# A change to a kernel

A Trainium2 kernel in raw Bass. Each change is traced through the code before it is run; then its result is given, and at the end why.

## The inputs

From the reference program:

~~~python
D_MODEL = 1024
BATCH = 1
SEQ = 512
DEPTH = 2
A_HEADS = 6
A_KDIM = 128
A_VDIM = 64
A_CHUNK = 64
B_HEADS = 6
B_HDIM = 64
B_BLOCK = 128
C_GROUPS = ((128, 1), (512, 4), (2048, 16))
C_HEADS_PER_GROUP = 4
C_HEADS = C_HEADS_PER_GROUP * len(C_GROUPS)
C_HDIM = 64
C_BLOCK = 128
D_FF = 2816
N_BRANCH = 3
N_NORMS = 6
EPS = 1e-6
NEG_BIG = -1e30
TINY = 1e-30
A_QK = A_HEADS * A_KDIM
A_V = A_HEADS * A_VDIM
B_W = B_HEADS * B_HDIM
C_W = C_HEADS * C_HDIM
C_OUT = C_HEADS_PER_GROUP * C_HDIM
IN_COLS = 2 * A_QK + 2 * A_V + 3 * B_W + 3 * C_W + N_BRANCH * D_MODEL
kernel_name = 'hybrid_hgrn2_stickbreak_dilated_macaron'
_drawn_inputs = setup_inputs
def setup_inputs(seed: int = 0) -> dict:
    key = jax.random.key(seed)
    ks = jax.random.split(key, 18)
    nrm = jax.random.normal
    f32 = jnp.float32
    return {
        'x': nrm(ks[0], (BATCH, SEQ, D_MODEL), f32),
        'c': nrm(ks[1], (BATCH, D_MODEL), f32),
        'w_ada': nrm(ks[2], (DEPTH, D_MODEL, 9 * D_MODEL), f32) * (0.5 * D_MODEL ** -0.5),
        'b_ada': nrm(ks[3], (DEPTH, 9 * D_MODEL), f32) * 0.01,
        'norm_g': 1.0 + 0.05 * nrm(ks[4], (DEPTH, N_NORMS, D_MODEL), f32),
        'ffn1_w_in': nrm(ks[5], (DEPTH, D_MODEL, 2 * D_FF), f32) * D_MODEL ** -0.5,
        'ffn1_w_out': nrm(ks[6], (DEPTH, D_FF, D_MODEL), f32) * D_FF ** -0.5,
        'w_in': nrm(ks[7], (DEPTH, D_MODEL, IN_COLS), f32) * D_MODEL ** -0.5,
        'hgrn_lb_logits': nrm(ks[8], (DEPTH, A_QK), f32),
        'hgrn_norm_g': 1.0 + 0.05 * nrm(ks[9], (DEPTH, A_VDIM), f32),
        'w_branch_a': nrm(ks[10], (DEPTH, A_V, D_MODEL), f32) * A_V ** -0.5,
        'w_branch_b': nrm(ks[11], (DEPTH, B_W, D_MODEL), f32) * B_W ** -0.5,
        'w_branch_c': nrm(ks[12], (DEPTH, C_OUT, D_MODEL), f32) * C_OUT ** -0.5,
        'w_out': nrm(ks[13], (DEPTH, D_MODEL, D_MODEL), f32) * D_MODEL ** -0.5,
        'ffn2_w_in': nrm(ks[14], (DEPTH, D_MODEL, 2 * D_FF), f32) * D_MODEL ** -0.5,
        'ffn2_w_out': nrm(ks[15], (DEPTH, D_FF, D_MODEL), f32) * D_FF ** -0.5,
    }
def setup_inputs(seed=0):
    import zlib
    import numpy as np
    out = dict(_drawn_inputs(seed))
    spreads = {}
    factors = {'b_ada': 2.873, 'hgrn_lb_logits': 4.549, 'hgrn_norm_g': 4.134}
    for name, (base, spread) in spreads.items():
        noise = np.random.default_rng([zlib.crc32(name.encode()), seed]).standard_normal(out[name].shape)
        drawn = base * np.exp(spread * noise) if base else spread * noise
        out[name] = jnp.asarray(drawn.astype(out[name].dtype))
    for name, factor in factors.items():
        out[name] = (out[name] * factor).astype(out[name].dtype)
    return out
~~~

## The kernel

This version passes the check below. Parts that the changes do not touch are left out, as marked.

~~~python
import math
from contextlib import ExitStack
import numpy as np
import concourse.bass as bass
from concourse import mybir
F32 = mybir.dt.float32
F32R = mybir.dt.float32r
U8 = mybir.dt.uint8
ALU = mybir.AluOpType
ACT = mybir.ActivationFunctionType
AX = mybir.AxisListType
P = 128
D = 1024
SEQ = 512
DEPTH = 2
KT = D // P
TT = SEQ // P
# ... lines 18 to 23 left out
B_HEADS, HD = 6, 64
C_HEADS, C_SLOTS = 12, 4
A_LEVELS = 7
QSCALE = HD ** -0.5
LN_LIFT = 2.0 ** 40
FI, FO = FT, FT // 2
COL_AQ, COL_AF, COL_AI, COL_AG = 0, 768, 1536, 1920
COL_BQ, COL_BK, COL_BV = 2304, 2688, 3072
COL_CQ, COL_CK, COL_CV = 3456, 4224, 4992
# ... lines 33 to 39 stand in the diff
MIX = []
ITEM_HEAD, ITEM_TOKEN = [], []
for _h in range(A_HEADS):
    ITEM_HEAD.append(len(MIX))
    ITEM_TOKEN.append(len(MIX) + (2 if _h == 0 else 1))
    MIX.append(("a", COL_AQ + P * _h, COL_AF + P * _h))
    if _h == 0:
        MIX.append(("b", COL_BQ, COL_BK))
    MIX.append(_TOKENS[_h])
    if _h in GATE_HEADS:
        MIX += _gate(GATE_HEADS.index(_h))
ITEM_B = len(MIX)
# ... lines 52 to 60 stand in the diff
ITEM_GATE = [m for m, x in enumerate(MIX) if x[0] == "gate"]
PAIR_KINDS = ("a", "b", "c")
TOKEN_KINDS = ("av", "ag", "bv", "cv")
TURNED_KINDS = ("avt", "agt", "bvt", "cvt")
PREPARE_AT, HEAD_AT = {}, {}
for _h in range(A_HEADS):
    _n = ITEM_HEAD[_h + 1] - ITEM_TOKEN[_h]
    for _k in range(8):
        PREPARE_AT[(ITEM_TOKEN[_h] + _n * _k // 8, _n * _k % 8)] = (_h, _k)
        HEAD_AT[(ITEM_HEAD[_h + 1], _k)] = (_h, _k)
NM = len(MIX)
# ... lines 72 to 77 left out
NG = G_FO2 + FO
assert NG % 2 == 0
def group_columns(g):
    if G_MIX <= g < G_BR and MIX[g - G_MIX][0] not in PAIR_KINDS:
        return KT * MIX[g - G_MIX][2]
    return 2048
TILE0 = [0]
for kind, _, _ in MIX:
    TILE0.append(TILE0[-1] + (TT if kind in TOKEN_KINDS else 1 if kind in ("avt", "agt", "bvt") else 2))
NTILES = TILE0[-1]
TURN_OF = {}
for m, (kind, _, _) in enumerate(MIX):
    if kind in TURNED_KINDS:
# ... lines 91 to 96 stand in the diff
Y_ENDS = 9
PARTS = 4
def used_count(g):
    return sum(x not in HALVED for x in range(g + 1))
def loads_of(g):
    return 3 if G_BR <= g < G_WO else 2
def loads_until(g):
    return sum(loads_of(x) for x in range(g % 2, g + 1, 2))
# ... lines 105 to 133 left out
        at, n = CONST[name]
# ... lines 135 to 161 left out
def body(nc, ctx, t, out):
    slopes = alibi_slopes(C_HEADS)
    base = (nc.sbuf_base + 31) // 32 * 32
    at = [base]
# ... lines 166 to 181 left out
    CC = sb("CC", [P, KT])
# ... lines 183 to 193 left out
    def const(name):
        a, n = CONST[name]
        return CT[:, a:a + n]
    ident, ones = const("ident"), const("ones")
    GH = sb("GH", [P, FT, SEQ], F32R, phase)
    GL = sb("GL", [P, FT, SEQ], F32R, phase + FT * 2048)
    at[0] = phase + 2 * FT * 2048
# ... lines 201 to 208 left out
    XP = sb("XP", [P, TT, D], F32, X_AT + 16384)
    SQJ = sb("SQJ", [P, TT, D], F32, X_AT + 32768)
    DG = AW[0]
    SS = sb("SS", [P, TT], F32, phase + 66048)
    FACC = [AACC[0], sb("AACC1", [P, SEQ], F32, phase + 69632)]
    U = sb("U", [P, KT, SEQ], F32, phase)
    YSQ = sb("YSQ", [P, KT, SEQ], F32, phase)
# ... lines 216 to 221 left out
    NR1 = sb("NR1", [P, SEQ], F32, phase + 77824)
# ... lines 223 to 234 left out
    AV = sb("AV", [P, TT, A_HEADS * A_V], F32, r1 + 12288)
    GN = sb("GN", [P, TT, A_HEADS * A_V], F32, r1 + 18432)
# ... lines 237 to 252 left out
    BQ = [sb(f"BQ{i}", [P, SEQ], F32, r1 + o) for i, o in enumerate((67584, 69632, 61952))]
    BK = [sb(f"BK{i}", [P, SEQ], F32, r1 + o) for i, o in enumerate((71680, 73728, 64000))]
    BV = sb("BV", [P, TT, B_HEADS * HD], F32, r1 + 75776)
    BZ = [sb(f"BZ{i}", [P, 1280], F32, r1 + 24576 + 5120 * i) for i in range(2)]
    BS = [sb(f"BS{i}", [P, 1280], F32, r1 + 34816 + 5120 * i) for i in range(2)]
# ... lines 258 to 261 left out
    CV = sb("CV", [P, TT, C_HEADS, HD + 1], F32, r1)
# ... lines 263 to 275 left out
    GT = [sb(f"GT{i}", [P, SEQ], F32, o) for i, o in enumerate(gate_at)]
    VT = [sb(f"VT{i}", [P, SEQ], F32, phase + 12288 + 2048 * i) for i in range(2)]
    y_at = [2048 * i for i in range(10)] + [55296 + 2048 * i for i in range(6)]
    YH = [sb(f"YH{i}", [P, SEQ], F32R, r1 + y_at[i]) for i in range(KT)]
    YL = [sb(f"YL{i}", [P, SEQ], F32R, r1 + y_at[KT + i]) for i in range(KT)]
    MA = [sb(f"MA{i}", [P, 3, SEQ], F32, phase + 6144 * i) for i in range(2)]
    PS = ctx.enter_context(nc.psum_tensor("PS", [P, 8, 512], F32))
# ... lines 283 to 288 left out
    def at(sem, n):
        return now[0] * per_layer[sem.num] + n
# ... lines 291 to 299 left out
    res_turned, res_out, stored = sig("res_turned"), [sig(f"res_out{i}") for i in range(2)], sig("stored")
# ... lines 301 to 304 left out
    mix_const = sig("mix_const", 16)
# ... lines 306 to 308 left out
    y_done, y_copied, y_sq, y_pair = (sig(n) for n in ("y_done", "y_copied", "y_sq", "y_pair"))
    n1_mm, n1_ln, n1_r = (sig(n) for n in ("n1_mm", "n1_ln", "n1_r"))
    z_done, x_done, x_sq, x_pair = (sig(n) for n in ("z_done", "x_done", "x_sq", "x_pair"))
# ... lines 312 to 316 left out
    vt_turned, vt_out = sig("vt_turned", NTURNS), sig("vt_out", NTURNS)
# ... lines 318 to 328 left out
    b_z, b_abs, b_e, b_ln, b_sp, b_spm, b_high, b_low, b_arg, b_a, b_pv, b_out = (
        sig(n, B_HEADS) for n in ("b_z", "b_abs", "b_e", "b_ln", "b_sp", "b_spm", "b_high", "b_low", "b_arg", "b_a",
                                  "b_pv", "b_out"))
# ... lines 332 to 357 left out
    def free(g):
# ... lines 359 to 363 left out
        last = used(back + NG)
        now[0] += 1
        return last
# ... lines 367 to 376 left out
    def projected(m, i):
        return used(G_MIX + m) if i == TILE0[m + 1] - TILE0[m] - 1 else (tile_done, at(tile_done, TILE0[m] - m + i + 1))
    def taken(tile):
        return tile_out[tile % 2], at(tile_out[tile % 2], tile // 2 + 1)
# ... lines 381 to 387 stand in the diff
        return slice(HALVES[half].start + e * P, HALVES[half].start + (e + 1) * P)
    def z_at(i, h):
        return {0: (2 + 3 * (h % 2), 0), 1: (3 + 3 * (h % 2), 0), 3: (3 + 3 * (h % 2), 384), 2: (4 + 3 * (h % 2), 0)}[i]
    ZCOL = {0: 0, 1: 512, 3: 896, 2: 1024}
# ... lines 392 to 395 left out
    def level_view(ap, lev, half=None):
# ... lines 397 to 413 left out
    with nc.Block() as block:
        @block.sync
        def _(sp):
# ... lines 417 to 438 left out
        def _(pe):
            pe.wait_ge(const_in, 16)
            pe.wait_ge(c_rows_in, 32)
            pe.transpose(PS[:, 0, 0:20], ROWS[0:20, :], ident[0:20, 0:20]).then_inc(c_turned, 1)
# ... lines 443 to 474 left out
        def _(act):
# ... lines 476 to 481 left out
            for i in range(TT):
                ins = act.activation(SQJ[:, i, :], XP[:, i, :], ACT.Square, accum_out=SS[:, i:i + 1])
# ... lines 484 to 501 left out
        def _(dve):
# ... lines 503 to 512 left out
            def chunk(ch):
                for k in range(ON_DVE[ch]):
# ... lines 515 to 518 left out
                    else:
                        dve.wait_ge(first_part, sum(ON_DVE[:ch]) + k)
                        ins = dve.scalar_tensor_tensor(acc, w, CC[:, k:k + 1], acc, ALU.mult, ALU.add)
# ... lines 522 to 536 left out
            for i in range(TT):
                ins = dve.tensor_scalar(DG[:, i * P:(i + 1) * P], ident, SS[:, i:i + 1], None, ALU.mult)
# ... lines 539 to 552 left out
    with nc.Block() as block:
            @block.sync
            def _(sp):
# ... lines 556 to 561 left out
                def ffn(f, g0, name, g1, name_out):
# ... lines 563 to 578 left out
                    if f:
                        sp.wait_ge(p_log, at(p_log, 3 * A_HEADS))
                        sp.wait_ge(b_spm, at(b_spm, B_HEADS))
                        sp.wait_ge(b_arg, at(b_arg, B_HEADS))
# ... lines 583 to 601 left out
                    if f == 0:
# ... lines 603 to 605 left out
                        sp.dma_start(CT[:, c:], t["const_f"][:, c:]).then_inc(mix_const, 16)
# ... lines 607 to 612 left out
                for l in range(DEPTH):
# ... lines 614 to 619 left out
                  for m, (kind, c0, c1) in enumerate(MIX):
                      raw = RAW[(G_MIX + m) % 2]
                      if kind in PAIR_KINDS:
# ... lines 623 to 629 stand in the diff
                          load(G_MIX + m, [(v[:, k:k + 4, :], w[:, k:k + 4, c0:c0 + c1]) for k in (0, 4)])
                  for i in range(4):
                      raw = RAW[(G_BR + i) % 2][:, :].rearrange("p (k c) -> p k c", k=KT)
                      load(G_BR + i, [(raw[:, k0:k0 + n, :],
                                       of_layer(name).rearrange("o (k p) c -> p (o k) c", p=P)[:, :, 256 * i:256 * i + 256])
                                      for name, k0, n in (("w_branch_a", 0, 3), ("w_branch_b", 3, 3), ("w_branch_c", 6, 2))])
# ... lines 636 to 639 left out
                  if l + 1 < DEPTH:
# ... lines 641 to 649 left out
            def _(pe):
                def three(o, ah, al, bh, bl, start, stop, skip=False):
                    pe.matmul(o, ah, bh, start=start, stop=skip, skip_group_check=skip)
                    pe.matmul(o, ah, bl, start=False, stop=skip, skip_group_check=skip)
                    return pe.matmul(o, al, bh, start=False, stop=stop or skip, skip_group_check=skip)
# ... lines 655 to 663 stand in the diff
                    mm = pe.matmul(y_at(half, 0), ones, XSQ[q][:, 0, :], start=(q == 0), stop=True, skip_group_check=True)
                    if q == 3:
                        mm.then_inc(n2_mm, 1)
                def input_tile(p, half, k):
                    pe.wait_ge(h_low, at(h_low, 16 * p + 8 * half + k + 1))
                def first_pair(p, g0, done):
# ... lines 670 to 672 left out
                    for half in range(2):
                        cols = HALVES[half]
# ... lines 675 to 678 left out
                            order += [(k, u, i) for u in range(2) for i in range(2) for k in range(KT // 2, KT)]
                        for n, (k, u, i) in enumerate(order):
                            if (u, i) == (0, 0):
# ... lines 682 to 687 stand in the diff
                                mm.then_inc(done(i), 1)
                            if not half and p and (u, i) == (1, 1) and 3 <= k <= 5:
                                x_sum(p, 1, k - 3)
# ... lines 691 to 712 left out
                def extra():
                    pe.wait_ge(first_part, sum(ON_DVE) + KT)
# ... lines 715 to 724 left out
                def rows_product(g0, n, rh, rl, ready, b, bank_free):
                    def column(i, j, half):
                        wh, wl = (w[:, :].rearrange("p (k c) -> p k c", k=2) for w in halves_of(g0 + i))
                        cols = HALVES[half]
# ... lines 729 to 749 left out
                    last = b == 3 * DEPTH - 1
# ... lines 751 to 766 left out
                def ffn_out(f, g0, b):
                    def ready(i):
                        pe.wait_ge(g_low, at(g_low, FT * f + 2 * i + 2))
                    def bank_free(half, j):
                        if (half, j) == (1, 4):
                            pe.wait_ge(x_done, at(x_done, 8 * b))
# ... lines 773 to 777 left out
                    rows_product(g0, FO, lambda k: GH[:, k, :], lambda k: GL[:, k, :], ready, b, bank_free)
                def output(half):
# ... lines 780 to 785 stand in the diff
                def project(m, k):
                    kind, c0, c1 = MIX[m]
                    slot = (G_MIX + m) % 2
                    parts = 2 * k + 2 if kind in TOKEN_KINDS else k // 2 + 1 if c1 == P else k + 1
                    if parts <= PARTS:
                        pe.wait_ge(*lows(G_MIX + m, parts))
                    if kind in TURNED_KINDS:
                        nk = c1 // P
                        i, k0, width = k * nk // 8, k * nk % 8, SEQ
                        wh = WH[slot][:, 0:KT * c1].rearrange("p (k h c) -> p k h c", k=KT, h=nk)
                        wl = WL[slot][:, 0:KT * c1].rearrange("p (k h c) -> p k h c", k=KT, h=nk)
                    elif kind in TOKEN_KINDS:
                        i, k0, nk, width = k // 2, 4 * (k % 2), 4, c1
                        wh = WH[slot][:, 0:KT * width].rearrange("p (k c) -> p k c", k=KT)
                        wl = WL[slot][:, 0:KT * width].rearrange("p (k c) -> p k c", k=KT)
                    else:
                        i, k0, nk, width = k // 4, 2 * (k % 4), 2, SEQ
# ... lines 803 to 811 stand in the diff
                        if kind in TOKEN_KINDS:
                            tok = slice(i * P, (i + 1) * P)
# ... lines 814 to 816 left out
                    if k0 + nk == KT:
                        mm.then_inc(w_used if k == 7 else tile_done, 1)
# ... lines 819 to 826 stand in the diff
                    if k == 0:
                        pe.wait_ge(i_qk, at(i_qk, h + 1))
                        pe.wait_ge(i_s0, at(i_s0, h))
                        pe.matmul(PS[:, 4, :], ones, QB[h % 2][:, :], start=True, stop=True).then_inc(i_diag, 1)
# ... lines 831 to 837 left out
                                           QL[n % 2][:, c, :], start=True, stop=True)
                        mm.then_inc(v_mm, 1)
# ... lines 840 to 851 stand in the diff
                        mm.then_inc(i_u, 1)
                def a_output(h):
# ... lines 854 to 861 left out
                            mm = pe.matmul(o, QB[h % 2][:, c * P:(c + 1) * P], ST[h % 2][:, c - 1, :], start=False, stop=True)
                    mm.then_inc(i_o, 1)
# ... lines 864 to 869 stand in the diff
                    for i in (0, 1, 3, 2):
                        bank, col = z_at(i, h)
                        mm = pe.matmul(PS[:, bank, col:col + zw(i)], BK[h // 2][pr, i * P:(i + 1) * P],
                                       BQ[h // 2][pr, i * P:SEQ], start=(i != 3), stop=True, skip_group_check=True)
                    mm.then_inc(b_z, 1)
                def b_args(h):
# ... lines 876 to 878 left out
                    for i in range(TT):
                        bank, col = z_at(i, h)
                        pe.matmul(PS[:, bank, col:col + P], CR[:, 0, :], CR[:, 3, :], start=False, stop=True, skip_group_check=True)
                        for j in range(i, TT):
                            for part in (BH, BSL[h % 2]):
                                mm = pe.matmul(PS[:, bank, col + P * (j - i):col + zw(i)], CR[:, 1 if j == i else 2, :],
                                               part[:, ZCOL[j]:ZCOL[j] + zw(j)], start=False, stop=True, skip_group_check=True)
                    mm.then_inc(b_arg, 1)
                def b_values(h):
                    pe.wait_ge(b_a, at(b_a, h + 1))
                    for j in range(TT):
                        for i in range(j + 1):
                            a = ZCOL[i] + P * (j - i)
                            mm = pe.matmul(PS[:, 4 + 3 * (h % 2), 256 + j * HD:256 + (j + 1) * HD], BA[h % 2][:, a:a + P],
                                           BV[:, i, h * HD:(h + 1) * HD], start=(i == 0 and j == 0), stop=True,
                                           skip_group_check=True)
                    mm.then_inc(b_pv, 1)
                def c_scores(n):
                    h, t0 = units[n]
                    pair, pr = h // 2, slice((h % 2) * HD, (h % 2) * HD + HD)
                    pe.wait_ge(*taken(TILE0[ITEM_C + pair] + 1))
                    if n == 0:
                        pe.wait_ge(b_out, at(b_out, B_HEADS))
# ... lines 902 to 913 left out
                def c_values(n):
                    h, t0 = units[n]
                    if n == 0:
                        pe.wait_ge(*taken(TILE0[ITEM_C] - 1))
                        pe.wait_ge(*taken(TILE0[ITEM_C] - 2))
# ... lines 919 to 921 left out
                    for q in range(4):
                        first, last = (q % 2 == 0, q % 2 == 1) if h < C_SLOTS else (True, True)
# ... lines 924 to 937 left out
                def mixers(m, k):
# ... lines 939 to 946 left out
                    hb = 2 * (m - (ITEM_B + 2)) + k // 4
# ... lines 948 to 963 left out
                def merge():
                    pe.wait_ge(yt_low, at(yt_low, KT))
                    pe.wait_ge(*taken(NTILES - 1))
                    pe.wait_ge(*taken(NTILES - 2))
# ... lines 968 to 984 left out
                for l in range(DEPTH):
# ... lines 986 to 989 left out
                    for m in range(2, NM):
                        for k in range(8):
                            if (m, k) == (3, 0):
                                pe.wait_ge(*taken(2))
# ... lines 994 to 1003 left out
            def _(act):
# ... lines 1005 to 1017 left out
                def root(sums, logs, roots, n, o, src):
                    cols = HALVES[n % 2]
                    act.wait_ge(sums, at(sums, n + 1))
                    act.activation(NLN[:, cols], src, ACT.Ln, bias=EPSC[:, 0:1], scale=1.0 / D).then_inc(logs, 1)
# ... lines 1022 to 1028 stand in the diff
                    y = PS[:, 3:8:4, HALVES[1]]
                    act.wait_ge(y_done, at(y_done, Y_ENDS * b + 1))
                    act.activation(YSQ[:, 7, :].rearrange("p (h t) -> p h t", h=2), y, ACT.Square).then_inc(y_sq, 1)
                    act.activation(Y7[:, :].rearrange("p (h t) -> p h t", h=2), y, ACT.Copy).then_inc(y_copied, 1)
                def square_y(b, half, q):
                    act.wait_ge(y_done, at(y_done, Y_ENDS * b + 2 + 4 * half + q))
                    n = 2 if q < 3 else 1
                    act.activation(YSQ[:, 2 * q:2 * q + n, HALVES[half]],
                                   PS[:, 4 * half + q, 0:n * SEQ // 2].rearrange("p (e t) -> p e t", e=n), ACT.Square).then_inc(y_sq, 1)
                def square_x(p, half, q):
                    if p:
                        act.wait_ge(x_done, at(x_done, 8 * (p - 1) + 4 * half + q + 1))
                    act.wait_ge(n2_mm, at(n2_mm, 2 * p + half))
                    act.activation(XSQ[q][:, :, :], X[:, 2 * q:2 * q + 2, HALVES[half]], ACT.Square).then_inc(x_sq, 1)
                def input_high(p, half, j):
                    cols, c = HALVES[half], 24 * (p % 3) + j
                    act.wait_ge(u_done, at(u_done, 16 * p + 8 * half + j + 1))
                    act.activation(HH[:, j, cols], U[:, j, cols], ACT.Identity, bias=MOD[:, c:c + 1]).then_inc(h_high, 1)
# ... lines 1047 to 1050 left out
                def boundary(b, g):
                    last = b == 3 * DEPTH - 1
# ... lines 1053 to 1200 left out
                def mixers(m, k):
# ... lines 1202 to 1219 left out
                    hb = 2 * (m - (ITEM_B + 2)) + k // 4
# ... lines 1221 to 1275 left out
            def _(dve):
                def columns(l, c0, c1, before, pre_of, post_of):
# ... lines 1278 to 1281 left out
                    for s in pre_of:
                        dve.scalar_tensor_tensor(PRE[:, s, :], mod[:, s, 1, :], 1.0, gains[:, s, 0, :],
                                                 ALU.add, ALU.mult).then_inc(ada_cols, 1)
                    for s in post_of:
                        dve.scalar_tensor_tensor(POST[:, s, :], mod[:, s, 2, :], 1.0 if s == 1 else 0.5,
                                                 gains[:, s, 1, :], ALU.mult, ALU.mult).then_inc(ada_cols, 1)
                def pair_add(b, half, q):
                    cols = HALVES[half]
                    dve.wait_ge(y_sq, at(y_sq, Y_ENDS * b + 2 + 4 * half + q))
                    dve.tensor_tensor(YSQ[:, 2 * q, cols], YSQ[:, 2 * q, cols], YSQ[:, 2 * q + 1, cols], ALU.add).then_inc(y_pair, 1)
                def residual(b, half, q):
                    s, cols = b % 3, HALVES[half]
                    if q == 0:
                        dve.wait_ge(n1_r, at(n1_r, 2 * b + half + 1))
                        if s == 1 and half == 0:
                            dve.wait_ge(x_back, at(x_back, 16))
                    for e in range(2):
                        j = 2 * q + e
                        y = Y7[:, cols] if j == 7 else y_at(half, j)
                        dve.scalar_tensor_tensor(Z[q][:, e, :], y, POST[:, s, j:j + 1], NR1[:, cols],
                                                 ALU.mult, ALU.mult).then_inc(z_done, 1)
                    dve.wait_ge(z_done, at(z_done, 16 * b + 8 * half + 2 * q + 2))
                    x = X[:, 2 * q:2 * q + 2, cols]
                    dve.tensor_tensor(x, x, Z[q][:, :, :], ALU.add).then_inc(x_done, 1)
# ... lines 1306 to 1308 left out
                def input_scaled(p, half, j):
                    cols, s = HALVES[half], p % 3
                    if j == 0:
                        dve.wait_ge(n2_r, at(n2_r, 2 * p + half + 1))
                    dve.scalar_tensor_tensor(U[:, j, cols], X[:, j, cols], PRE[:, s, j:j + 1], NR2[:, cols],
                                             ALU.mult, ALU.mult).then_inc(u_done, 1)
                def input_low(p, half, j):
                    cols, c = HALVES[half], 24 * (p % 3) + j
# ... lines 1317 to 1325 stand in the diff
                            if j == KT - 1:
                                input_low(p, half, j)
                            between(j // 2)
                    if not between:
                        input_low(p, half, KT - 1)
                def boundary(b, g):
                    last = b == 3 * DEPTH - 1
                    if not last:
# ... lines 1334 to 1336 left out
                    if not last:
# ... lines 1338 to 1340 left out
                    for q in range(4):
                        residual(b, 0, q)
                        if q and not last:
                            square_pair(b + 1, 0, q - 1)
                        if q in (1, 3):
                            pair_add(b, 1, q // 2)
# ... lines 1347 to 1352 stand in the diff
                            residual(b, 1, q)
                        return
                    def second(q):
# ... lines 1356 to 1362 stand in the diff
                def output():
                    for n in (5, 7):
# ... lines 1365 to 1401 left out
                def ffn_tile(f, g0, i, u):
# ... lines 1403 to 1405 left out
                    dve.tensor_tensor(SB[u][:, :], SB[u][:, :], PS[:, 2 * u + 1, :], ALU.mult).then_inc(gated, 1)
# ... lines 1407 to 1410 left out
                def extra_piece(k):
                    acc, w = FACC[1][:, :], AWE[k // 4][:, k % 4, :]
                    if k == 0:
                        dve.wait_ge(first_in[FIRST_WAVE], 32)
                        ins = dve.tensor_scalar(acc, w, CC[:, k:k + 1], None, ALU.mult)
                    else:
                        dve.wait_ge(first_part, sum(ON_DVE) + k)
                        ins = dve.scalar_tensor_tensor(acc, w, CC[:, k:k + 1], acc, ALU.mult, ALU.add)
                    ins.then_inc(first_part, 1)
                def ada_pieces(f, i, u):
                    for k in range(4 * u, 4 * u + 4):
# ... lines 1422 to 1424 left out
                        if k == 0:
                            dve.wait_ge(ada_sum, at(ada_sum, max(ADA_BEFORE[f] + i - 1, 0)))
                            ins = dve.tensor_scalar(acc, w, CC[:, k:k + 1], None, ALU.mult)
                        else:
                            dve.wait_ge(ada_part, at(ada_part, n + KT))
                            ins = dve.scalar_tensor_tensor(acc, w, CC[:, k:k + 1], acc, ALU.mult, ALU.add)
                        ins.then_inc(ada_part, 1)
# ... lines 1432 to 1435 left out
                def take(m, i):
                    kind, c0, width = MIX[m]
# ... lines 1438 to 1441 left out
                    ps = PS[:, bank(tile), :]
                    if kind in TURNED_KINDS:
                        dst = VT[TURN_OF[tile] % 2][:, :]
                        if kind == "cvt":
                            dst, ps = dst.rearrange("p (c i) -> p c i", c=4), ps.rearrange("p (i c) -> p c i", c=4)
                        ins = dve.tensor_copy(dst, ps)
                    elif kind == "av":
                        c = c0 - COL_AI
                        ins = dve.tensor_copy(AV[:, i, c:c + width], ps[:, 0:width])
                    elif kind == "ag":
                        c = c0 - COL_AG
                        ins = dve.tensor_copy(GN[:, i, c:c + width], ps[:, 0:width])
                    elif kind == "bv":
                        c = c0 - COL_BV
                        ins = dve.tensor_copy(BV[:, i, c:c + width], ps[:, 0:width])
                    elif kind == "b":
                        p = ITEM_PAIR.index(m)
                        if p == 0:
                            dve.wait_ge(*taken(i))
                        if p == 2:
                            dve.wait_ge(i_oout, at(i_oout, A_HEADS))
                        ins = dve.tensor_scalar(BQ[p][:, :], ps, QSCALE, None, ALU.mult) if i == 0 else \
                            dve.tensor_copy(BK[p][:, :], ps)
                    elif kind == "cv":
                        gi = (c0 - COL_CV) // 256
                        ins = dve.tensor_copy(CV[:, i, 4 * gi:4 * gi + 4, 0:HD], ps[:, 0:256].rearrange("p (h d) -> p h d", d=HD))
                    elif kind == "c":
                        p = m - ITEM_C
# ... lines 1470 to 1472 left out
                        if p >= 2:
                            dst, ps = dst.rearrange("p (c i) -> p c i", c=4), ps.rearrange("p (i c) -> p c i", c=4)
                        ins = dve.tensor_scalar(dst, ps, QSCALE, None, ALU.mult) if i == 0 else dve.tensor_copy(dst, ps)
                    else:
# ... lines 1477 to 1479 left out
                        ins = dve.tensor_copy(GT[n][:, :], ps)
                    ins.then_inc(tile_out[tile % 2], 1)
                def take_turned(tile):
                    n = TURN_OF[tile]
# ... lines 1484 to 1490 stand in the diff
                    else:
                        dst, c = {"avt": (AV, COL_AI), "agt": (GN, COL_AG), "bvt": (BV, COL_BV)}[kind]
                        ins = dve.tensor_copy(dst[:, :, c0 - c:c0 - c + P], ps.rearrange("p (c d) -> p c d", c=TT))
                    ins.then_inc(vt_out, 1)
                def a_prepare(h, k):
                    if k == 0:
                        dve.wait_ge(*taken(TILE0[ITEM_HEAD[h]] + 1))
# ... lines 1498 to 1503 left out
                    if k == 3:
                        dve.wait_ge(p_sg, at(p_sg, h + 1))
                        dve.tensor_tensor(AQ[h % 2][:, :], QF[:, 0, :], W2[:, 0, :], ALU.mult).then_inc(p_q, 1)
                        dve.tensor_scalar(W1[:, 0, :], W2[:, 1, :], OML[:, h:h + 1], LBC[:, h:h + 1], ALU.mult, ALU.add).then_inc(p_f, 1)
# ... lines 1508 to 1514 left out
                    if k == 6:
                        if h == 0:
                            dve.wait_ge(mix_const, at(mix_const, 16))
# ... lines 1518 to 1523 left out
                        dve.tensor_tensor_scan(AB[h % 2][:, :], const("reset"), AB[h % 2][:, :], 0.0, ALU.mult, ALU.add).then_inc(p_log, 1)
# ... lines 1525 to 1541 left out
              PS[0:keys, 2 + n % 2, 0:256].rearrange("p (c b r) -> p c b r", c=TT, r=half)).then_inc(v_out, 1)
# ... lines 1543 to 1560 left out
               level_view(aq[:, :], k, 1), level_view(AE[n % 2][:, :], k, 1), ALU.mult).then_inc(v_scaled, 1)
                    if k == 0:
# ... lines 1563 to 1569 left out
                        dve.tensor_tensor(s[:, :, :], PS[:, 4, :].rearrange("p (c t) -> p c t", c=TT),
                                          ident.unsqueeze(1).broadcast_to([P, TT, P]), ALU.mult).then_inc(i_s0, 1)
                        dve.wait_ge(i_s0, at(i_s0, h + 1))
                    if k == 3:
                        dve.wait_ge(i_eb, at(i_eb, h + 1))
                        dve.tensor_tensor(QB[h % 2][:, :], aq[:, :], EB[:, :], ALU.mult).then_inc(i_qb, 1)
                    if k == 1:
                        dve.wait_ge(i_decay, at(i_decay, h + 1))
                        dve.tensor_tensor(KD[:, :], KD[:, :], ak[:, :], ALU.mult).then_inc(i_kd, 1)
                    if k == 6:
# ... lines 1580 to 1582 left out
                        for c in (1, 2):
                            dve.wait_ge(i_st, at(i_st, 3 * h + c))
                            dve.scalar_tensor_tensor(st[:, c, :], st[:, c - 1, :], EB[:, (c + 1) * P - 1:(c + 1) * P],
                                                     PS[:, 6, c * A_V:(c + 1) * A_V], ALU.mult, ALU.add).then_inc(i_st, 1)
# ... lines 1587 to 1592 left out
                def a_norm(k):
# ... lines 1594 to 1596 left out
                    if k == 4:
                        dve.wait_ge(i_oout, at(i_oout, A_HEADS))
                        dve.tensor_tensor(sq, oa, oa, ALU.mult).then_inc(an, 1)
# ... lines 1600 to 1602 left out
                        dve.tensor_tensor(gn, gn, NGR[:, :].unsqueeze(1).broadcast_to([P, TT * A_HEADS, A_V]), ALU.mult).then_inc(an, 1)
                    if k == 6:
                        dve.wait_ge(an_r, at(an_r, 1))
                        dve.tensor_tensor(oa, oa, ARS[:, 2, :].unsqueeze(2).broadcast_to([P, TT * A_HEADS, A_V]), ALU.mult).then_inc(an, 1)
                        dve.wait_ge(an, at(an, 4))
                        dve.tensor_tensor(oa, oa, gn, ALU.mult).then_inc(an, 1)
                def b_softplus(h):
                    dve.wait_ge(b_ln, at(b_ln, h + 1))
                    dve.wait_ge(b_arg, at(b_arg, max(h - 1, 0)))
                    s, z, o = 3 * (h % 2), BZ[h % 2], BS[h % 2]
# ... lines 1613 to 1618 stand in the diff
                def b_output(h):
                    dve.wait_ge(b_pv, at(b_pv, h + 1))
                    dve.tensor_copy(OB[:, :, h * HD:(h + 1) * HD],
                                    PS[:, 4 + 3 * (h % 2), 256:512].rearrange("p (c d) -> p c d", c=TT)).then_inc(b_out, 1)
                def c_unit(n):
                    if n < NU:
# ... lines 1625 to 1630 left out
                        if wide:
                            dist = const("del0")[:, t0 * 2 * P:(t0 + 2) * 2 * P].rearrange("p (t s) -> p t s", t=nt)
                        else:
                            dist = const("del1" if h < 8 else "del2").unsqueeze(1).broadcast_to([P, 4, P])
                        dve.scalar_tensor_tensor(cs, dist, slopes[h], PS[:, 2 + n % 2, :].rearrange("p (t s) -> p t s", t=nt),
                                                 ALU.mult, ALU.add).then_inc(c_bias, 1)
# ... lines 1637 to 1648 left out
                def combine(k):
# ... lines 1650 to 1660 left out
                    if k == 3:
# ... lines 1662 to 1676 left out
                        dve.tensor_tensor(OF[:, :, :].rearrange("p t (h d) -> p t h d", d=HD), CX[0][:, :, :, 0:HD],
                                          w[4].unsqueeze(3).broadcast_to([P, TT, C_SLOTS, HD]), ALU.mult).then_inc(cmb, 1)
                def mixers(m, k):
# ... lines 1680 to 1703 left out
                    hb = 2 * (m - (ITEM_B + 2)) + k // 4
# ... lines 1705 to 1724 left out
                for l in range(DEPTH):
# ... lines 1726 to 1750 left out
                    for j in range(KT):
# ... lines 1752 to 1757 left out
                        for n in range(3):
                            ins = dve.tensor_tensor(MA[j % 2][:, n, :], PS[:, 3 * (j % 2) + n, :], GT[8 * n + j][:, :], ALU.mult)
                        ins.then_inc(br_mul, 1)
# ... lines 1761 to 1777 left out
            def _(pool):
                def a_head(h, k):
                    if k == 0:
# ... lines 1781 to 1783 left out
                        pool.tensor_tensor(QB[h % 2][:, :], AQ[h % 2][:, :], AK[h % 2][:, :], ALU.mult).then_inc(i_qk, 1)
                def mixers(m, k):
                    if (m, k) in HEAD_AT:
                        a_head(*HEAD_AT[(m, k)])
                    if (m, k) == (2, 0):
# ... lines 1789 to 1803 stand in the diff
                for l in range(DEPTH):
                    now[0] = l
                    for m in range(2, NM):
# ... lines 1807 to 1829 left out
~~~

## The check

Each version is built for the chip and then run in the instruction-level simulator with its race detector on. The run must end, and the outputs must be finite and agree with the reference within bounds. A version can fail by a data race, a semaphore race, a deadlock, NaN or inf, wrong values, a read of memory that it has not written, or a refusal by the build. The simulator fills memory that was never written with NaN and refuses most reads of bytes that still belong to an earlier tile.

## Change 1, to the kernel above

~~~diff
--- before.py
+++ after.py
@@ -33,7 +33,7 @@
 COL_GATE = 5760
 _TOKENS = [("av", COL_AI, 256), ("avt", COL_AI + 256, 128), ("ag", COL_AG, 256), ("agt", COL_AG + 256, 128),
            ("bv", COL_BV, 256), ("bvt", COL_BV + 256, 128)]
-GATE_HEADS = (1, 2, 3, 5)
+GATE_HEADS = (0, 1, 3, 5)
 EARLY = len(GATE_HEADS)
 def _gate(i):
     return [("gate", COL_GATE + 256 * i, 256)]
@@ -52,9 +52,9 @@
 ITEM_HEAD.append(ITEM_B)
 ITEM_TOKEN.append(ITEM_B + 1)
 ITEM_C = ITEM_B + 5
-ITEM_PAIR = [1, ITEM_B, ITEM_B + 1]
-MIX += ([("b", COL_BQ + P * p, COL_BK + P * p) for p in range(1, 3)]
-        + [("cv", COL_CV, 256), ("cvt", COL_CV + 256, 256), ("cvt", COL_CV + 512, 256)]
+ITEM_PAIR = [1, ITEM_B, ITEM_B + 2]
+MIX += ([("b", COL_BQ + P, COL_BK + P), ("cv", COL_CV, 256), ("b", COL_BQ + 2 * P, COL_BK + 2 * P)]
+        + [("cvt", COL_CV + 256, 256), ("cvt", COL_CV + 512, 256)]
         + [("c", COL_CQ + P * p, COL_CK + P * p) for p in range(6)])
 for _i in range(EARLY, 12):
     MIX += _gate(_i)
@@ -91,6 +91,10 @@
         for i in range(TILE0[m + 1] - TILE0[m]):
             TURN_OF[TILE0[m] + i] = len(TURN_OF)
 NTURNS = len(TURN_OF)
+APART = {}
+for m, (kind, _, _) in enumerate(MIX):
+    if kind in TOKEN_KINDS and TILE0[m] >= 8:
+        APART[TILE0[m] + 2], APART[TILE0[m] + 3] = 5, 6
 ROW_ENDS = (G_MIX, G_FFN2, NG)
 HALVED = tuple(g for e in ROW_ENDS for g in (e - 2, e - 1))
 HALVES = (slice(0, SEQ // 2), slice(SEQ // 2, SEQ))
@@ -381,7 +385,13 @@
     def y_at(half, j):
         return PS[:, 4 * half + j // 2, HALVES[j % 2]]
     def bank(tile):
-        return tile if tile < 8 else tile % 2
+        return tile if tile < 8 else APART[tile] if tile in APART else tile % 2
+    def apart_before(tile, bank):
+        return [x for x in APART if x < tile and APART[x] == bank][-1:]
+    def turn_bank(tile):
+        return 5 if tile < TILE0[ITEM_B] else tile % 2
+    def turns_until(tile):
+        return sum(x < tile for x in TURN_OF)
     def ada_bank(f, i):
         return 2 if (f, i) == (0, FI // 2 - 1) else 4 + i % 2
     def cols_of(half, e):
@@ -623,7 +633,7 @@
                           v = raw[:, :].rearrange("p (k h c) -> p k h c", k=KT, h=2)
                           load(G_MIX + m, [(v[:, :, h, :], w[:, :, c:c + P]) for h, c in enumerate((c0, c1))])
                       else:
-                          if m == ITEM_TOKEN[1]:
+                          if m == ITEM_TOKEN[0]:
                               sp.wait_ge(x_done, at(x_done, 8 * (3 * l + 1)))
                               sp.dma_start(XD[:, :, :], X[:, :, :]).then_inc(x_kept, 16)
                           v = raw[:, 0:KT * c1].rearrange("p (k c) -> p k c", k=KT)
@@ -655,9 +665,14 @@
                 def pair_sums(b, half):
                     cols = HALVES[half]
                     for q in range(4):
-                        if q == 0:
-                            pe.wait_ge(y_pair, at(y_pair, 8 * b + 4 * half + 4))
-                        mm = pe.matmul(y_at(half, 7), ones, YSQ[:, 2 * q, cols], start=(q == 0), stop=True, skip_group_check=True)
+                        if half:
+                            if q == 0:
+                                pe.wait_ge(n1_ln, at(n1_ln, 2 * b + 1))
+                                pe.wait_ge(x_done, at(x_done, 8 * b + 4))
+                            pe.wait_ge(y_pair, at(y_pair, 8 * b + 5 + q))
+                        elif q == 0:
+                            pe.wait_ge(y_pair, at(y_pair, 8 * b + 4))
+                        mm = pe.matmul(y_at(0, 7), ones, YSQ[:, 2 * q, cols], start=(q == 0), stop=True, skip_group_check=True)
                     mm.then_inc(n1_mm, 1)
                 def x_sum(p, half, q):
                     pe.wait_ge(x_pair, at(x_pair, 8 * p + 4 * half + q + 1))
@@ -682,6 +697,8 @@
                                 input_tile(p, half, k)
                             if (p, half, k, u, i) == (0, 0, 0, 1, 0):
                                 pe.wait_ge(*lows(g0 + 2))
+                            if p and (half, k, u, i) == (0, 0, 1, 1):
+                                pe.wait_ge(n1_ln, at(n1_ln, 2 * p))
                             mm = three(PS[:, 2 * u + i, cols], w4[u][0][:, k, i, :], w4[u][1][:, k, i, :],
                                        HH[:, k, cols], HL[:, k, cols], k == 0, True, True)
                             if k == KT - 1 and half:
@@ -780,6 +797,8 @@
                     pe.wait_ge(x_done, at(x_done, 8 * (3 * DEPTH - 1) + 4 * half + 4))
                     for i in range(2):
                         for j in range(2):
+                            if (half, i, j) == (0, 1, 1):
+                                pe.wait_ge(n1_ln, at(n1_ln, 6 * DEPTH))
                             for k in range(4):
                                 mm = pe.transpose(PS[:, 4 * half + 2 * i + j, k * P:(k + 1) * P], X[:, 4 * j + k, cols_of(half, i)], ident)
                             mm.then_inc(res_turned, 1)
@@ -803,9 +822,9 @@
                         wh = WH[slot][:, :].rearrange("p (k h c) -> p k h c", k=KT, h=2)
                         wl = WL[slot][:, :].rearrange("p (k h c) -> p k h c", k=KT, h=2)
                     tile = TILE0[m] + i
-                    if k0 == 0 and tile >= 8:
+                    if k0 == 0 and tile >= 8 and tile not in APART:
                         pe.wait_ge(tile_out[tile % 2], at(tile_out[tile % 2], tile // 2))
-                        if tile - 2 in TURN_OF:
+                        if tile - 2 in TURN_OF and turn_bank(tile - 2) != 5:
                             pe.wait_ge(vt_out, at(vt_out, TURN_OF[tile - 2] + 1))
                     o = PS[:, bank(tile), 0:width]
                     for kk in range(k0, k0 + nk):
@@ -819,8 +838,10 @@
                 def turn_values(tile):
                     n = TURN_OF[tile]
                     pe.wait_ge(*taken(tile))
+                    for x in apart_before(tile, 5):
+                        pe.wait_ge(*taken(x))
                     for c in range(TT):
-                        mm = pe.transpose(PS[:, tile % 2, c * P:(c + 1) * P], VT[n % 2][:, c * P:(c + 1) * P], ident)
+                        mm = pe.transpose(PS[:, turn_bank(tile), c * P:(c + 1) * P], VT[n % 2][:, c * P:(c + 1) * P], ident)
                     mm.then_inc(vt_turned, 1)
                 def a_head(h, k):
                     aq, ab, ak = AQ[h % 2], AB[h % 2], AK[h % 2]
@@ -840,12 +861,19 @@
                     if k == 3:
                         pe.wait_ge(i_kd, at(i_kd, h + 1))
                         pe.wait_ge(i_kdt, at(i_kdt, h))
+                        turns = turns_until(TILE0[ITEM_HEAD[h + 1]])
+                        if turns:
+                            pe.wait_ge(vt_out, at(vt_out, turns))
+                        for x in apart_before(TILE0[ITEM_HEAD[h + 1]], 5):
+                            pe.wait_ge(*taken(x))
                         for c in range(TT - 1):
                             mm = pe.transpose(PS[:, 5, c * P:(c + 1) * P], KD[:, c * P:(c + 1) * P], ident)
                         mm.then_inc(i_turn, 1)
                     if k == 5:
                         pe.wait_ge(i_kdt, at(i_kdt, h + 1))
                         pe.wait_ge(i_st, at(i_st, 3 * h))
+                        for x in apart_before(TILE0[ITEM_HEAD[h + 1]], 6):
+                            pe.wait_ge(*taken(x))
                         for c in range(TT - 1):
                             mm = pe.matmul(PS[:, 6, c * A_V:(c + 1) * A_V], KDT[:, c, :], AV[:, c, h * A_V:(h + 1) * A_V],
                                            start=True, stop=True)
@@ -864,6 +892,9 @@
                 def b_scores(h):
                     pr = slice((h % 2) * HD, (h % 2) * HD + HD)
                     pe.wait_ge(*taken(TILE0[ITEM_PAIR[h // 2]] + 1))
+                    if h == 1:
+                        for x in (5, 6):
+                            pe.wait_ge(*taken(apart_before(TILE0[ITEM_C], x)[0]))
                     if h == 0:
                         pe.wait_ge(i_oout, at(i_oout, A_HEADS))
                     pe.wait_ge(b_out, at(b_out, max(h - 1, 0)))
@@ -1022,7 +1053,7 @@
                     act.wait_ge(logs, at(logs, n + 1))
                     act.activation(o[:, cols], NLN[:, cols], ACT.Exp, scale=-0.5).then_inc(roots, 1)
                 def root_y(b, half):
-                    root(n1_mm, n1_ln, n1_r, 2 * b + half, NR1, y_at(half, 7))
+                    root(n1_mm, n1_ln, n1_r, 2 * b + half, NR1, y_at(0, 7))
                 def root_x(p, half):
                     root(n2_mm, n2_ln, n2_r, 2 * p + half, NR2, y_at(half, 0))
                 def square_y7(b):
@@ -1317,9 +1348,10 @@
                     dve.wait_ge(h_high, at(h_high, 16 * p + 8 * half + j + 1))
                     dve.scalar_tensor_tensor(HL[:, j, cols], U[:, j, cols], MOD[:, c:c + 1],
                                              HH[:, j, cols].bitcast(F32), ALU.add, ALU.subtract).then_inc(h_low, 1)
-                def inputs(p, half, between=None):
+                def inputs(p, half, between=None, ahead=0):
                     for j in range(KT):
-                        input_scaled(p, half, j)
+                        if j >= ahead:
+                            input_scaled(p, half, j)
                         if j:
                             input_low(p, half, j - 1)
                         if j % 2 and between:
@@ -1347,6 +1379,9 @@
                     if not last:
                         square_pair(b + 1, 0, 3)
                     pair_add(b, 1, 2)
+                    if not last:
+                        input_scaled(b + 1, 0, 0)
+                        input_scaled(b + 1, 0, 1)
                     pair_add(b, 1, 3)
                     if last:
                         for q in range(4):
@@ -1356,7 +1391,7 @@
                         residual(b, 1, q)
                         if q:
                             square_pair(b + 1, 1, q - 1)
-                    inputs(b + 1, 0, second)
+                    inputs(b + 1, 0, second, 2)
                     square_pair(b + 1, 1, 3)
                     inputs(b + 1, 1)
                     low(g + 2)
@@ -1484,7 +1519,7 @@
                     m = max(x for x in range(NM) if TILE0[x] <= tile)
                     kind, c0, _ = MIX[m]
                     dve.wait_ge(vt_turned, at(vt_turned, n + 1))
-                    ps = PS[:, tile % 2, :]
+                    ps = PS[:, turn_bank(tile), :]
                     if kind == "cvt":
                         head = (c0 - COL_CV) // HD + 2 * (tile - TILE0[m])
                         ins = dve.tensor_copy(CV[:, :, head:head + 2, 0:HD], ps.rearrange("p (c h d) -> p c h d", c=TT, h=2))
@@ -1613,6 +1648,13 @@
                     dve.scalar_tensor_tensor(o[:, 0:512], PS[:, 2 + s, :], 0.0, z[:, 0:512], ALU.max, ALU.add)
                     dve.scalar_tensor_tensor(o[:, 512:1024], PS[:, 3 + s, :], 0.0, z[:, 512:1024], ALU.max, ALU.add)
                     dve.scalar_tensor_tensor(o[:, 1024:1280], PS[:, 4 + s, 0:256], 0.0, z[:, 1024:1280], ALU.max, ALU.add).then_inc(b_sp, 1)
+                    dve.wait_ge(b_sp, at(b_sp, h + 1))
+                    if h == 0:
+                        dve.wait_ge(mix_const, at(mix_const, 16))
+                    for i in range(TT):
+                        d = o[:, ZCOL[i]:ZCOL[i] + P]
+                        ins = dve.tensor_tensor(d, d, const("strict"), ALU.mult)
+                    ins.then_inc(b_spm, 1)
                 def b_lows(h):
                     dve.wait_ge(b_high, at(b_high, h + 1))
                     dve.tensor_tensor(BSL[h % 2][:, :], BS[h % 2][:, :], BH[:, :].bitcast(F32), ALU.subtract).then_inc(b_low, 1)
@@ -1789,15 +1831,6 @@
                         pool.wait_ge(*used(G_MIX + 1))
                         for i in range(2):
                             pool.memset(KL[i][:, :], 0.0).then_inc(kl_set, 1)
-                    hb = 2 * (m - (ITEM_B + 2)) + k // 4
-                    if k % 4 == 2 and 0 <= hb < B_HEADS:
-                        if hb == 0:
-                            pool.wait_ge(mix_const, at(mix_const, 16))
-                        pool.wait_ge(b_sp, at(b_sp, hb + 1))
-                        for i in range(TT):
-                            a = BS[hb % 2][:, ZCOL[i]:ZCOL[i] + P]
-                            ins = pool.tensor_tensor(a, a, const("strict"), ALU.mult)
-                        ins.then_inc(b_spm, 1)
                     if (m, k) == (ITEM_B + 3, 0):
                         pool.wait_ge(i_oout, at(i_oout, A_HEADS))
                         pool.memset(CV[:, :, :, HD:HD + 1], 1.0).then_inc(c_ones, 1)
~~~

### Trace

1. Hunks in order.
- `GATE_HEADS` becomes (0,1,3,5), which renumbers MIX.
- The tail becomes b, cv, b, cvt, cvt, and `ITEM_PAIR[2]` is ITEM_B+2.
- `APART` gives the last two tiles of late token items banks 5 and 6. `turn_bank` gives early turns bank 5.
- The X store moves to `ITEM_TOKEN[0]`.
- `pair_sums` and `root_y` for half 1 move to `y_at(0, 7)` in bank 3. Waits are added in `pair_sums`, `first_pair` and `output`.
- `project`, `turn_values`, `a_head` and `b_scores` get changed waits.
- `input_scaled` for j=0 and 1 moves ahead of `pair_add(b, 1, 3)`.
- The strict mask of BS moves from Pool to VectorE.

2. Layout. Items: 0 a, 1 b, 2 av, 3 gate, 4 a, 5 avt, 6 gate, 7 a, 8 ag, 9 a, 10 agt, 11 gate, 12 a, 13 bv, 14 a, 15 bvt, 16 gate, 17 b, 18 cv, 19 b, 20 and 21 cvt, 22 to 27 c, 28 to 35 gates. `ITEM_B`=17 and `ITEM_C`=22 agree. Tiles: av 4–7, gate 8–9, avt 12, ag 17–20, agt 23, bv 28–31, bvt 34, b 37–38, cv 39–42, b 43–44, cvt 45–48. APART = {19:5, 20:6, 30:5, 31:6, 41:5, 42:6}. Turns are 12, 23, 34, 45–48, seven in all.

3. May tile 19 write bank 5 without a wait? It starts at PE (8,4). Head 1 ran at item 7: its transposes at (7,3) fill bank 5, and (7,5) waits `i_kdt` >= 2, so the bank is drained. The same holds for tile 30 after head 3 at item 12 and tile 41 after head 5 at item 17.

4. May tile 20 write bank 6 at (8,6)? Head 1's `i_u` product is read by VectorE at k==6 of item 7. Tile 18 at (8,2) waits `tile_out[0]` >= 9, tile 16, the second a tile. That take needs `used` of item 7, signalled only by PE (7,7); what puts the state updates first is PE's own wait at (7,7) for `v_out` >= 12, which VectorE signals after them. PE's `v_out` waits at (12,7) and (17,7) do this for 31 and 42. The unprinted call place of `a_output` is not needed for this.

5. Readers afterwards. Head 2 at item 9 waits tile 19 before bank 5 and tile 20 before bank 6, by `apart_before(21, ...)`. Head 4 at item 14 waits 30 and 31. `b_scores(1)` writes banks 5, 6 and 7, and waits 41 and 42; those takes depend only on PE item 18, and hb=1 comes at (19,4). There is no cycle.

6. Turns in bank 5. Turn 12 follows head 0's transposes, drained at (4,5). Turn 23 waits tile 19, and head 2 was drained at (9,5). Turn 34 waits tile 30. Could the new `vt_out` wait at (7,3) precede its own turn on PE? The former code made the tile at k=4 of the item after avt wait for avt's turn, so turn 12 is queued before (6,4). For agt and bvt the next items are gates 11 and 16, ahead of heads at 12 and 17. Counts are 0,1,1,2,2,3 for heads 0 to 5. The dropped `vt_out` wait for tile 14 is right, since turn 12 leaves bank 0 alone. Tile 47 still waits turn 45 in bank 1.

7. Tile counts. Tile 21 waits `tile_out[1]` >= 10, odd tiles through 19. Tile 43 waits 21, through 41. Both cover the older occupant of bank 1. Tiles 8 and 9 wait for 6 and 7, so banks 4–7 hold nothing pending at head 0, now item 4.

8. X store. Item 2 is av, so it takes the else branch and the store is reached. It waits for all eight `x_done` of the block. Could high or low of item 2 be needed sooner? `boundary` calls high and low of item 2 last, after the half-1 inputs, and these themselves need all residuals. The store now comes before gate 0 at item 3; the take's wait on `x_kept` and `gate_at` are left out.

9. Half-1 sums in bank 3. The half-0 sum is read by Ln, closed by `n1_ln` >= 2b+1. VectorE reads y(0,6) in bank 3, closed by `x_done` >= 8b+4. `y_pair` at 8b+5+q matches half-1 pair order 0,1,2,3. `start` at q==0 clears bits across bank 3; the Trainium skill says the data stay, and no open group is left there. Y7 was copied before.

10. Next writers of bank 3. `first_pair` meets bank 3 first at k=0, u=i=1, and waits `n1_ln` >= 2p = 2b+2, the half-1 Ln. In `output`, half 0, i=j=1 is bank 3, and 6*DEPTH = 12 equals two roots times six blocks. The PE call order of `pair_sums(b, 1)` is left out; it must precede these, as their `n1_ln` waits need its sum.

11. `input_scaled` ahead. U and YSQ share `phase`. The early writes are U[:,0:2,0:256]; `pair_add(b, 1, 3)` uses planes 6 and 7, columns 256:512. PE's reads of half-0 YSQ ended before `n1_r`, which `residual(b, 0, 0)` awaited. Bytes are disjoint, and `u_done` order is unchanged with ahead=2.

12. Can that move deadlock? j=0 waits `n2_r` 2p+1, hence `x_sum` of half 0 and `root_x`, while `pair_add(b, 1, 3)` is still queued. It would hang if PE ran `pair_sums(b, 1)`, or ScalarE `root_y(b, 1)`, first. Those call lines are left out. The old VectorE order (`square_pair(b+1, 0, 3)` ahead of the last pair adds, then `n2_r` awaited before half 1's `n1_r`) suits the safe order.

13. Mask on VectorE. `b_sp` is awaited by the same engine before the in-place product, `mix_const` at h==0. Both inputs are 128-partition SBUF tensors. One `b_spm` per head remains. The removed Pool `hb` has no later printed use in that function; the ones memset keeps its `i_oout` wait.

14. cv ahead of pair 2. Takes of tiles 39–42 now precede VectorE's `i_oout` wait at p==2. Their CV bytes end at (3*12+3)*260+256 = 10396 from r1, below AV at 12288. What lies in r1 up to there is left out. Groups of heads 4–11, which reach AV's first bytes, are copied from items 20 and 21, after that wait. BQ[2] and BK[2] keep theirs. Pair 2 is needed by hb=4 at (21,0), after item 19.

15. Weighing. No printed line yields a fault. Riskiest new access is the half-1 sum in bank 3, closed by the `n1_ln` and `x_done` waits and by the new wait in `first_pair`. Residual risks are the unseen call order behind step 12, which would hang, and the unseen tenant in step 14, which would race. The forecast is a pass.

Verdict before the run: it passes the check (chance of passing: 75 in 100).

### Result

The version passed the check.

## Why change 1 passed

A near version failed with a data race:

~~~text
PsumBankConflict: PSUM bank conflict (core 0): Activation READ(PS) and the earlier PE WRITE(PS) both use PSUM bank 3, partitions 0-31, and nothing orders them: the earlier instruction is PE instruction #15640 and engine Activation is only synchronized with PE instructions through #15624.
Prior Instruction I-18875 :  PE Matmult out=[dt.float32@PS_set+1920:[[4096, 128], [1, 128]]] in=[dt.float32@CT_58_set:[[2560, 128], [1, 128]], dt.float32@X_49_set+3712:[[4096, 128], [1, 128]]] start_tensor_calc=True stop_tensor_calc=True is_transpose=True tile_size=(128, 128) tile_position=(0, 0)  update:S[res_turned]++1
[cut]
~~~

From that version to this one:

~~~diff
--- before.py
+++ after.py
@@ -798,4 +798,6 @@
                     for i in range(2):
                         for j in range(2):
+                            if (half, i, j) == (0, 1, 1):
+                                pe.wait_ge(n1_ln, at(n1_ln, 6 * DEPTH))
                             for k in range(4):
                                 mm = pe.transpose(PS[:, 4 * half + 2 * i + j, k * P:(k + 1) * P], X[:, 4 * j + k, cols_of(half, i)], ident)
~~~

The easiest place to break is bank 3 at the end. `pair_sums` and `root_y` now put the half-1 sum at `y_at(0, 7)`, the bank that `output(0)` overwrites at i=1, j=1. The older wait there, `8 * (3 * DEPTH - 1) + 4 * half + 4`, is 44 for half 0: it covers the half-0 residuals, not the half-1 Ln. The line that keeps it right is `pe.wait_ge(n1_ln, at(n1_ln, 6 * DEPTH))`, 12, two roots for each of six blocks.

The near version lacks only that wait. Its message names a PE transpose at PS element 1920 = 3*512 + 384 (bank 3, k=3), reading X at 3712 = 7*512 + 128 (plane 7, columns from 128): half 0, i=1, j=1. The Activation read is not printed in full; it is likely `root_y(b, 1)` of the last block. The numbers fit: `output(0)` issues 16 transposes, and 15640 - 16 = 15624, likely the last sum matmul.

The deciding rule is in the message, and the Trainium skill's PSUM page agrees: two engines on one bank and quadrant must be ordered, whatever the columns. Before the change, half 1's sum stood in bank 7, which `output(0)` does not touch. The collision on a chip is not run.

The trace in hindsight. The forecast was right. Step 10 decided it: it lists the next writers of bank 3 and recounts 12 for the added wait, which the near run shows to be needed. Steps 10 and 12 rested on left-out call order, and steps 8 and 14 on left-out lines (`gate_at`, the take's wait, other tenants of r1). The pass settles the hang doubted in step 12 and, for the simulator, the race doubted in step 14; it settles nothing about the chip.

To carry over. When a value moves to another PSUM bank, list every later writer of the new bank, including the closing output code, and check that each waits for the value's last reader and not merely for an earlier half's work.
